# A change to a kernel

A Trainium2 kernel in Tile. Each change is traced through the code before it is run; then its result is given, and at the end why.

## The inputs

From the reference program:

~~~python
D_MODEL = 1024
BATCH = 1
SEQ = 1024
DEPTH = 2
N_CONV_LAYERS = DEPTH // 2
N_MLA_LAYERS = DEPTH - N_CONV_LAYERS
CONV_WIDTH = 3
V_HEAD_DIM = 128
N_HEADS = D_MODEL // V_HEAD_DIM
QK_NOPE_DIM = 128
QK_ROPE_DIM = 64
KV_LORA_RANK = D_MODEL // 4
Q_LORA_RANK = 3 * D_MODEL // 8
D_FF = -(-8 * D_MODEL // (3 * 256)) * 256
ROPE_THETA = 10000.0
RMS_EPS = 1e-6
Q_BLOCK = 128
kernel_name = "yoco_shortconv_mla_hybrid"
_drawn_inputs = setup_inputs
def setup_inputs(seed: int = 0) -> dict:
    key = jax.random.key(seed)
    ks = iter(jax.random.split(key, 32))
    f32 = jnp.float32
    res_scale = (2 * DEPTH) ** -0.5
    def w(shape, fan_in, extra=1.0):
        return jax.random.normal(next(ks), shape, f32) * (fan_in ** -0.5) * extra
    def gain(shape):
        return 1.0 + 0.02 * jax.random.normal(next(ks), shape, f32)
    na, nm = N_CONV_LAYERS, N_MLA_LAYERS
    x = jax.random.normal(next(ks), (BATCH, SEQ, D_MODEL), f32)
    positions = jnp.broadcast_to(jnp.arange(SEQ, dtype=jnp.int32), (BATCH, SEQ))
    return {
        "x": x,
        "positions": positions,
        "conv_norm_g": gain((na, D_MODEL)),
        "conv_w_in": w((na, D_MODEL, 3 * D_MODEL), D_MODEL),
        "conv_w": w((na, CONV_WIDTH, D_MODEL), CONV_WIDTH),
        "conv_w_out": w((na, D_MODEL, D_MODEL), D_MODEL, res_scale),
        "conv_ffn_norm_g": gain((na, D_MODEL)),
        "conv_ffn_w13": w((na, D_MODEL, 2 * D_FF), D_MODEL),
        "conv_ffn_w2": w((na, D_FF, D_MODEL), D_FF, res_scale),
        "kv_norm_g": gain((D_MODEL,)),
        "w_dkv": w((D_MODEL, KV_LORA_RANK + QK_ROPE_DIM), D_MODEL),
        "kv_latent_norm_g": gain((KV_LORA_RANK,)),
        "w_ukv": w((KV_LORA_RANK, N_HEADS * (QK_NOPE_DIM + V_HEAD_DIM)), KV_LORA_RANK),
        "mla_norm_g": gain((nm, D_MODEL)),
        "mla_w_dq": w((nm, D_MODEL, Q_LORA_RANK), D_MODEL),
        "mla_q_norm_g": gain((nm, Q_LORA_RANK)),
        "mla_w_uq": w((nm, Q_LORA_RANK, N_HEADS * (QK_NOPE_DIM + QK_ROPE_DIM)), Q_LORA_RANK),
        "mla_w_o": w((nm, N_HEADS * V_HEAD_DIM, D_MODEL), N_HEADS * V_HEAD_DIM, res_scale),
        "mla_ffn_norm_g": gain((nm, D_MODEL)),
        "mla_ffn_w13": w((nm, D_MODEL, 2 * D_FF), D_MODEL),
        "mla_ffn_w2": w((nm, D_FF, D_MODEL), D_FF, res_scale),
        "final_norm_g": gain((D_MODEL,)),
    }
def setup_inputs(seed=0):
    import zlib
    import numpy as np
    out = dict(_drawn_inputs(seed))
    spreads = {}
    factors = {'conv_norm_g': 3.21,
     'conv_ffn_norm_g': 6.997,
     'kv_norm_g': 8.0,
     'kv_latent_norm_g': 8.0,
     'mla_norm_g': 8.0,
     'mla_q_norm_g': 8.0,
     'mla_ffn_norm_g': 23.564,
     'final_norm_g': 8.724}
    for name, (base, spread) in spreads.items():
        noise = np.random.default_rng([zlib.crc32(name.encode()), seed]).standard_normal(out[name].shape)
        drawn = base * np.exp(spread * noise) if base else spread * noise
        out[name] = __import__('jax').numpy.asarray(drawn.astype(out[name].dtype))
    for name, factor in factors.items():
        out[name] = (out[name] * factor).astype(out[name].dtype)
    return out
~~~

## The kernel

This version passes the check below. Parts that the changes do not touch are left out, as marked.

~~~python
from contextlib import ExitStack
import numpy as np
import concourse.bass as bass
import concourse.tile as tile
from concourse import mybir
from concourse._compat import with_exitstack
F32 = mybir.dt.float32
F32R = mybir.dt.float32r
I32 = mybir.dt.int32
AF = mybir.ActivationFunctionType
ALU = mybir.AluOpType
AX = mybir.AxisListType
P = 128
S = 1024
D = 1024
KD = D // P
DFF = 2816
KF = DFF // P
H = 8
ROPE = 64
KVL = 256
QL = 384
EPS = 1e-6
SCALE = float((128 + ROPE) ** -0.5)
FMAX = float(np.finfo(np.float32).max)
GROUP = 3
SQ0 = 3
ATT_PS = (2, 4)
DEPTH = 2
NPT = 9
TC = {"schedule_with_timeline_sim": True}
def _parts(value, nparts, bits):
    out, rest = [], value
    for _ in range(nparts):
        e = np.floor(np.log2(abs(rest)))
        q = 2.0 ** (e - bits + 1)
        a = np.floor(rest / q) * q
        out.append(float(a))
        rest -= a
    return out
@with_exitstack
def trunk(ctx, tc, aps, out):
    nc = tc.nc
    A = aps
    const = ctx.enter_context(tc.tile_pool(name="const", bufs=1))
    slots = ctx.enter_context(tc.tile_pool(name="slots", bufs=1))
    phase = {}
    def enter(name):
        if "stack" in phase:
            phase["stack"].close()
        phase["stack"] = ExitStack()
        phase["pool"] = phase["stack"].enter_context(tc.tile_pool(name=name, bufs=1))
    def enter_psum(two, one):
        if "pstack" in phase:
            phase["pstack"].close()
        phase["pstack"] = ExitStack()
        phase["psum"] = phase["pstack"].enter_context(tc.tile_pool(name="ps", bufs=1, space=bass.MemoryType.PSUM))
        phase["ps"] = (two, one)
    small = ctx.enter_context(tc.tile_pool(name="small", bufs=2))
    dram = ctx.enter_context(tc.tile_pool(name="dram", bufs=1, space=bass.MemoryType.DRAM))
    NSLOT = 30
    def slot(name, dt=F32, shape=None):
        return slots.tile(shape or [P, S], dt, name=name, tag="act", bufs=NSLOT)
    tmp = lambda name, shape=None, dt=F32: slot(name, dt, shape)
    def raw_tile(name):
        return slots.tile([P, S], F32, name=name, tag="raw", bufs=5)
    def hi_tile(name):
        return slots.tile([P, S], F32R, name=name, tag="whi", bufs=4)
    def lo_tile(name):
        return slots.tile([P, S], F32R, name=name, tag="wlo", bufs=4)
    def pslot(name, tag, bufs, dt=F32, shape=None):
        return phase["pool"].tile(shape or [P, S], dt, name=name, tag=tag, bufs=bufs)
    def work(name, shape=None, dt=F32):
        return pslot(name, "t", 7, dt, shape or [P, S])
    def half_tile(name):
        return pslot(name, "u", 2, F32, [P, 512])
    def ps2(name):
        return phase["psum"].tile([P, S], F32, name=name, tag="ps2", bufs=phase["ps"][0])
    def ps1(name):
        return phase["psum"].tile([P, 512], F32, name=name, tag="ps1", bufs=phase["ps"][1])
    def move(dst, src):
        nc.gpsimd.dma_start(dst, src)
    def split(hi, lo, src, gain=None, eng=None):
        if gain is None:
            nc.scalar.copy(out=hi, in_=src)
            (eng or nc.vector).tensor_tensor(lo, src, hi.bitcast(F32), ALU.subtract)
        else:
            nc.scalar.activation(hi, src, AF.Copy, scale=gain)
            nc.vector.scalar_tensor_tensor(lo, src, gain, hi.bitcast(F32), ALU.mult, ALU.subtract)
    def weight(name, src, shape, parts=None):
        raw, hi, lo = raw_tile(name + "_raw"), lo_tile(name + "_hi"), lo_tile(name + "_lo")
        n = int(np.prod(shape[1:]))
        view = lambda t: t[:, :n].rearrange("p (k m) -> p k m", m=shape[2])
        if parts is not None:
            dst = raw[:, :n].rearrange("p (k h m) -> p k h m", k=parts[0], h=parts[1])
            for k in range(parts[0]):
                nc.sync.dma_start(dst[:, k], src[:, k])
        else:
            nc.sync.dma_start(view(raw), src)
        return raw, hi, lo, n, view
    def wsplit(name, src, shape, parts=None):
        raw, hi, lo, n, view = weight(name, src, shape, parts)
        split(hi[:, :n], lo[:, :n], raw[:, :n], eng=nc.gpsimd)
        return view(hi), view(lo)
    def halves_of(ps):
        return [ps[:, :512], ps[:, 512:]] if not isinstance(ps, list) else ps
    def gemm(ps, wh, wl, xh, xl, kc, first=True, last=True):
        ps = halves_of(ps)
        hs = [slice(0, 512), slice(512, S)]
        for i, k in enumerate(kc):
            st, en = first and i == 0, last and i == len(kc) - 1
            for q in range(2):
                nc.tensor.matmul(ps[q], lhsT=wh(k), rhs=xh(k)[:, hs[q]], start=st, stop=False)
            for q in range(2):
                nc.tensor.matmul(ps[q], lhsT=wh(k), rhs=xl(k)[:, hs[q]], start=False, stop=False)
            for q in range(2):
                nc.tensor.matmul(ps[q], lhsT=wl(k), rhs=xh(k)[:, hs[q]], start=False, stop=en)
    def three(ps, wh, wl, xh, xl, st, en):
        nc.tensor.matmul(ps, lhsT=wh, rhs=xh, start=st, stop=False)
        nc.tensor.matmul(ps, lhsT=wh, rhs=xl, start=False, stop=False)
        nc.tensor.matmul(ps, lhsT=wl, rhs=xh, start=False, stop=en)
    ident = const.tile([P, P], F32, name="ident")
    ones = const.tile([P, P], F32, name="ones")
    nc.vector.memset(ones, 1.0)
    vec = const.tile([P, P], F32, name="vec")
# ... lines 126 to 142 left out
    cmask = const.tile([P, P], F32, name="cmask")
    nc.gpsimd.dma_start(cmask, A["cmask"])
    def gcol(nm, k):
        return vec[:, col[nm] + k:col[nm] + k + 1]
    def square_acc(acc, src, first, new=tmp):
        if first:
            nc.scalar.activation(acc, src, AF.Square)
        else:
            sq = new("sq")
            nc.scalar.activation(sq, src, AF.Square)
            nc.vector.tensor_tensor(acc, acc, sq, ALU.add)
    def rsqrt(sums, nt, dim):
        var = small.tile([P, KD], F32, name="var")[:, :nt]
        nc.vector.tensor_scalar(var, sums, 1.0 / dim, EPS, ALU.mult, ALU.add)
        r = small.tile([P, KD], F32, name="r")[:, :nt]
        nc.scalar.activation(r, var, AF.Sqrt)
        nc.vector.reciprocal(r, r)
        e = small.tile([P, KD], F32, name="e")[:, :nt]
        nc.vector.tensor_tensor(e, r, r, ALU.mult)
        nc.vector.tensor_tensor(e, e, var, ALU.mult)
        nc.vector.tensor_scalar(e, e, -0.5, 1.5, ALU.mult, ALU.add)
        rs = small.tile([P, KD], F32, name="rs", bufs=3)[:, :nt]
        nc.vector.tensor_tensor(rs, r, e, ALU.mult)
        return rs
    def token_sums(blocks):
        sp = ps1("sp")
        for tb, parts in enumerate(blocks):
            for i, a in enumerate(parts):
                nc.tensor.matmul(sp[:, tb:tb + 1], lhsT=a, rhs=ones[:, 0:1], start=i == 0, stop=i == len(parts) - 1)
        return sp[:, :len(blocks)]
    def blocks_of(*tiles, n=4):
        return [[t[:, b * P:(b + 1) * P] for t in tiles] for b in range(n)]
    def diagonals(dg, rs, nt):
        nc.vector.tensor_tensor(dg[:, :nt * P].rearrange("p (a b) -> p a b", b=P),
                                ident.unsqueeze(1).broadcast_to([P, nt, P]),
                                rs.unsqueeze(2).broadcast_to([P, nt, P]), ALU.mult)
    def bcast(dg, n):
        out = []
        for q in range(n):
            rp = ps1("rp")
            nc.tensor.matmul(rp, lhsT=ones, rhs=dg[:, q * 512:(q + 1) * 512], start=True, stop=True)
            out.append(rp)
        return out
    def diag(new, sums, nt, dim=D):
        dg = new("dg")[:, :nt * P]
        diagonals(dg, rsqrt(sums, nt, dim), nt)
        return dg
    class Stream:
        def __init__(self):
            self.h = [None] * KD
            self.acc = None
    st = Stream()
    hd = dram.tile([KD, P, S], F32, name="hd")
    md = {"conv": dram.tile([KD, P, S], F32, name="md_conv")}
    for nm in ("f1", "f2"):
        md[nm] = dram.tile([7, KF // 2, P, 512], F32, name="md_" + nm)
        md[nm + "w"] = dram.tile([7, (KF // 2 + 1) // 2, P, S], F32, name="mw_" + nm)
    class Steps:
        def __init__(self):
            self.pe, self.pre, self.post = [], {}, {}
        def add(self, fn):
            self.pe.append(fn)
            return len(self.pe) - 1
        def before(self, n, *fns):
            self.pre.setdefault(max(n, 0), []).extend(fns)
        def after(self, n, *fns):
            self.post.setdefault(n, []).extend(fns)
        def run(self):
            end = max([len(self.pe)] + [n + 1 for n in (*self.pre, *self.post)])
            with tc.manual_schedule():
                for n in range(end):
                    for fn in self.pre.get(n, ()):
                        fn()
                    if n < len(self.pe):
                        self.pe[n]()
                    for fn in self.post.get(n, ()):
                        fn()
    class Operand:
        def __init__(self, gname):
            self.gname, self.raw, self.X, self.late = gname, {}, {}, []
        def block(self, f, t, kk, R):
            b = slot("xraw")
            for c in range(2):
                k = f * 4 + 2 * kk + c
                nc.vector.scalar_tensor_tensor(b[:, c * 512:(c + 1) * 512], st.h[k][:, t * 512:(t + 1) * 512],
                                               gcol(self.gname, k), R, ALU.mult, ALU.mult)
            self.raw.setdefault((f, t), {})[kk] = b
            return b
        def flush(self):
            while self.late:
                self.late.pop(0)()
        def part(self, name, kk, b):
            hi, lo = slot("xh", F32R), slot("xl", F32R)
            nc.scalar.copy(out=hi, in_=b)
            self.late.append(lambda: nc.vector.tensor_tensor(lo, b, hi.bitcast(F32), ALU.subtract))
            self.X.setdefault(name, {})[kk] = (hi, lo)
        def first(self, f, kk, R):
            b = self.block(f, 0, kk, R)
            self.flush()
            self.part((f, 0), kk, b)
        def sub(self, o, a, b):
            nc.vector.tensor_tensor(o, a, b, ALU.subtract)
        def second(self, new):
            B, T2 = self.raw, {}
            def t12(kk):
                self.flush()
                self.sub(B[0, 0][kk], B[0, 1][kk], B[0, 0][kk])
                T2[kk] = slot("xraw")
                self.sub(T2[kk], B[1, 1][kk], B[0, 0][kk])
                self.part("T2", kk, T2[kk])
            def t3(kk):
                self.sub(B[0, 1][kk], B[1, 1][kk], B[0, 1][kk])
                self.flush()
                self.part("T3", kk, B[0, 1][kk])
            def t1(kk):
                self.part("T1", kk, B[0, 0][kk])
            def t4(kk):
                self.sub(T2[kk], B[1, 0][kk], T2[kk])
                self.flush()
                self.part("T4", kk, T2[kk])
            def last(kk):
                self.part((1, 1), kk, B[1, 1][kk])
                self.flush()
            out = []
            for kk in range(2):
                out += [lambda kk=kk: (new(0, kk), self.flush()), lambda kk=kk: new(1, kk), lambda kk=kk: t12(kk)]
            return out + [lambda f=f, kk=kk: f(kk) for f in (t3, t1, t4, last) for kk in range(2)]
    class Quad:
        def __init__(self, wv, ca, cb, first, done):
            self.wv, self.ca, self.cb, self.first, self.done = wv, ca, cb, first, done
            self.W, self.bank = {}, {}
        def load(self, c):
            r = raw_tile("wr")
            nc.sync.dma_start(r.rearrange("p (k m) -> p k m", m=P), self.wv[:, :, c:c + P])
            return r
        def load_a(self):
            self.ra = self.load(self.ca)
        def load_b(self):
            self.rb = self.load(self.cb)
# ... lines 282 to 293 left out
        S1 = None
        def sums(self):
            self.S1 = half_tile("wsum")
            gt = nc.gpsimd.tensor_tensor
            a, b = self.ra, self.rb
            gt(self.S1, b[:, :512], b[:, 512:], ALU.add)
            gt(b[:, :512], a[:, :512], b[:, :512], ALU.subtract)
            gt(a[:, :512], self.S1, a[:, :512], ALU.subtract)
            gt(a[:, 512:], a[:, 512:], a[:, :512], ALU.subtract)
        def product(self, i, X):
            h, l, o = self.W[i]
            self.bank[i] = ps1("q")
            for c in range(4):
                xh, xl = X[c // 2]
                cs = slice(c % 2 * 512, c % 2 * 512 + 512)
                ws = slice(o + c * P, o + (c + 1) * P)
                three(self.bank[i], h[:, ws], l[:, ws], xh[:, cs], xl[:, cs], c == 0, c == 3)
        def evict(self, name):
            b = self.bank.pop(name)
            add = lambda o, a: nc.vector.tensor_tensor(o, b, a, ALU.add)
            if name == 1:
                self.C1 = work("c1")
                nc.scalar.copy(out=self.C1[:, 512:], in_=b)
            elif name == 2:
                add(self.C1[:, :512], self.C1[:, 512:])
                if self.first != AF.Copy:
                    nc.scalar.activation(self.C1[:, :512], self.C1[:, :512], self.first)
            elif name == 6:
                add(self.C1[:, 512:], self.C1[:, 512:])
            elif name == 7:
                self.C2 = work("c2")
                add(self.C2[:, :512], self.C1[:, 512:])
            elif name == 5:
                add(self.C2[:, 512:], self.C2[:, :512])
                add(self.C1[:, 512:], self.C1[:, 512:])
            elif name == 4:
                add(self.C2[:, :512], self.C2[:, :512])
            else:
                add(self.C1[:, 512:], self.C1[:, 512:])
                if self.first != AF.Copy:
                    nc.scalar.activation(self.C1[:, 512:], self.C1[:, 512:], self.first)
        def add(self, steps, op, name):
            n = steps.add(lambda: self.product(
                name, op.X[{1: (0, 0), 2: (1, 0), 6: "T2", 7: "T3", 5: "T1", 4: "T4", 3: (1, 1)}[name]]))
            steps.after(n, lambda: self.evict(name))
            if name == 3:
                steps.after(n + 1, lambda: self.done(self.C1, self.C2))
            return n
    FILL = 5
    def up(steps, quads, op):
# ... lines 344 to 360 left out
        for x in quads[2:]:
# ... lines 362 to 370 left out
            if m is None:
                m = n[x, 6] - 2
                steps.before(m - 9, x.load_a, x.load_b)
            steps.before(m - 3, x.sums)
            steps.before(n[x, 6] - 2, lambda x=x: x.pair(6, 3))
            steps.before(n[x, 7] - 2, lambda x=x: x.pair(7, 4))
            steps.before(n[x, 5] - 2, lambda x=x: x.pair(5))
        return n0
    def load_h(order):
        for n in order:
            st.h[n] = slot("h")
            nc.sync.dma_start(st.h[n], hd[n])
    def complete(n, t, final, keep=True):
        final(n, t)
        if t and keep:
            nc.sync.dma_start(hd[n], st.h[n])
    class Plain:
        def __init__(self, steps, wv, groups, x, final):
            self.ends = []
            for t in range(2):
                for cb in range(2):
                    self.product(steps, wv, groups, x, final, t, cb)
        def product(self, steps, wv, groups, x, final, t, cb):
            banks = []
            for g, ks in enumerate(groups):
                n, box = len(ks) * 512, {}
                def load(box=box, ks=ks, n=n):
                    box["raw"] = raw_tile("wp")[:, :n]
                    nc.sync.dma_start(box["raw"].rearrange("p (k m) -> p k m", m=512),
                                      wv[:, ks[0]:ks[-1] + 1, cb * 512:(cb + 1) * 512])
                def parts(box=box, n=n):
                    box["w"] = hi_tile("wp_hi")[:, :n], lo_tile("wp_lo")[:, :n]
                    split(*box["w"], box["raw"])
                for c in range(len(ks)):
                    def run(box=box, g=g, c=c, ks=ks):
                        if g == 0 and c == 0:
                            banks.extend(ps1("pl") for _ in range(4))
                        wh, wl = box["w"]
                        xh, xl = x.get(t, g, c)
                        for q in range(4):
                            ws = slice(c * 512 + q * P, c * 512 + (q + 1) * P)
                            three(banks[q], wh[:, ws], wl[:, ws], xh, xl, g == 0 and c == 0,
                                  g == len(groups) - 1 and c == len(ks) - 1)
                    s = steps.add(run)
                    if c == 0:
                        steps.before(s - 7, load)
                        steps.before(s - 2, parts)
                        if cb == 0:
                            x.prepare(steps, s, t, g)
            self.ends.append(s)
            def evict(q):
                n = cb * 4 + q
                hv = st.h[n][:, t * 512:(t + 1) * 512]
                nc.vector.tensor_tensor(hv, hv, banks[q], ALU.add)
                complete(n, t, final)
            for q in range(4):
                steps.after(s + (q if not (t and cb) else 0), lambda q=q: evict(q))
    class Streamed:
        def __init__(self, m, groups, start):
            self.m, self.groups, self.start, self.p = m, groups, start, {}
        def prepare(self, steps, s, t, g):
            box, ks = {}, self.groups[g]
            def load():
                box["x"] = slot("m")
                nc.sync.dma_start(box["x"].rearrange("p (k t) -> p k t", k=len(ks)),
                                  self.m[ks[0]:ks[-1] + 1, :, t * 512:(t + 1) * 512].rearrange("k p t -> p k t"))
            def parts():
                self.p[t, g] = slot("mh", F32R), slot("ml", F32R)
                split(*self.p[t, g], box["x"])
            steps.before(max(s - 8, self.start + 1) if g == len(self.groups) - 1 else s - 8, load)
            steps.before(s - 2, parts)
        def get(self, t, g, c):
            return [x[:, c * 512:(c + 1) * 512] for x in self.p[t, g]]
    class Kept:
        def __init__(self, O, groups):
            self.O, self.groups = O, groups
        def prepare(self, *a):
            pass
        def get(self, t, g, c):
            return [x[:, t * 512:(t + 1) * 512] for x in self.O[self.groups[g][c] - self.groups[0][0]]]
    SEVEN = (
        (((1, 0), (1, 1), 1), ((0, 0),), ((1, 0, 1), (1, 1, -1))),
# ... lines 453 to 459 left out
    LAST = {(1, 0): 2, (0, 0): 4, (0, 1): 5, (1, 1): 6}
    class Down:
        def __init__(self, steps, m, ws, nk, w, final, keep=True):
            self.m, self.ws, self.half, self.final, self.keep = m, ws, nk // 2, final, keep
            self.groups = [list(range(a, min(a + 2, self.half))) for a in range(0, self.half, 2)]
            self.wv = w.rearrange("(k p) n -> p k n", p=P)
            self.ends = []
            for i in range(7):
                self.product(steps, i)
        def product(self, steps, i):
            wb, mb, outs = SEVEN[i]
            banks = []
            for g, ks in enumerate(self.groups):
                n = len(ks) * 512
                box = {}
                def load_m(box=box, ks=ks, n=n):
                    box["m"] = slot("m")[:, :n]
                    nc.sync.dma_start(box["m"].rearrange("p (k t) -> p k t", t=512),
                                      self.m[i, ks[0]:ks[-1] + 1].rearrange("k p t -> p k t"))
                def load_w(box=box, g=g, ks=ks, n=n):
                    r = box["w"] = raw_tile("w2")[:, :n]
                    if len(wb) == 3:
                        nc.sync.dma_start(r, self.ws[i, g][:, :n])
                    else:
                        (cb, kb), = wb
                        k = kb * self.half + ks[0]
                        nc.sync.dma_start(r.rearrange("p (k m) -> p k m", m=512),
                                          self.wv[:, k:k + len(ks), cb * 512:(cb + 1) * 512])
                def parts(box=box, n=n):
                    for key in ("m", "w"):
                        hi, lo = hi_tile(key + "p_hi")[:, :n], lo_tile(key + "p_lo")[:, :n]
                        split(hi, lo, box[key])
                        box[key + "p"] = (hi, lo)
                for c, k in enumerate(ks):
                    def run(box=box, c=c, g=g, k=k):
                        if k == 0:
                            banks.extend(ps1("dn") for _ in range(4))
                        (mh, ml), (wh, wl) = box["mp"], box["wp"]
                        cs = slice(c * 512, (c + 1) * 512)
                        for q in range(4):
                            ws = slice(c * 512 + q * P, c * 512 + (q + 1) * P)
                            three(banks[q], wh[:, ws], wl[:, ws], mh[:, cs], ml[:, cs], k == 0, k == self.half - 1)
                    s = steps.add(run)
                    if c == 0:
                        if i == 0 and g == 0:
                            self.start = s
                            steps.before(s, lambda: load_h((4, 5, 6, 7, 0, 1, 2, 3)))
                        steps.before(max(s - 8, self.start + 2) if g == len(self.groups) - 1 else s - 8, load_m)
                        steps.before(s - 7, load_w)
                        steps.before(s - 2, parts)
            self.ends.append(s)
            todo = [(q, *o) for q in range(4) for o in outs]
            def evict(q, cb, t, sign):
                hv = st.h[cb * 4 + q][:, t * 512:(t + 1) * 512]
                nc.vector.tensor_tensor(hv, hv, banks[q], ALU.add if sign > 0 else ALU.subtract)
                if LAST[cb, t] == i:
                    complete(cb * 4 + q, t, self.final, self.keep)
            for j, o in enumerate(todo):
                steps.after(s + (j // 2 if i < 6 else 0), lambda o=o: evict(*o))
    class Norm:
        def __init__(self):
            self.sq = [[], []]
        def add(self, n, t):
            sq = work("nsq")[:, :512]
            nc.scalar.activation(sq, st.h[n][:, t * 512:(t + 1) * 512], AF.Square)
            a = self.sq[t]
            a.append(sq)
            if len(a) > 2 and not (t and n > 4):
                nc.vector.tensor_tensor(a[0], a[0], a.pop(1), ALU.add)
        def sums(self, t):
            return token_sums(blocks_of(*self.sq[t]))
    class Boundary:
        def __init__(self, gname):
            self.op, self.norm = Operand(gname), Norm()
        def first(self, steps, n, at):
            def R():
                self.R0 = work("R0")[:, :512]
                nc.scalar.copy(out=self.R0, in_=bcast(self.d, 1)[0])
            steps.before(n, lambda: setattr(self, "d", diag(half_tile, self.norm.sums(0), 4)))
            steps.before(n + 1, R)
            for m, (f, kk) in zip(at, ((0, 0), (0, 1), (1, 0), (1, 1))):
                steps.before(m, lambda f=f, kk=kk: self.op.first(f, kk, self.R0))
            steps.before(at[-1], self.op.flush)
        def second(self, steps, n):
            steps.before(n + 2, lambda: setattr(self, "d", diag(half_tile, self.norm.sums(1), 4)))
            steps.before(n + 4, lambda: setattr(self, "R1", bcast(self.d, 1)[0]))
            todo = self.op.second(lambda f, kk: self.op.block(f, 1, kk, self.R1))
            for m, fn in zip((4, 4, 5, 6, 7, 8, 9, 10, 11, 11, 12, 13, 14, 15), todo):
                steps.before(n + m, fn)
    x2 = A["x"].rearrange("a b c -> (a b) c")
    w_in = A["conv_w_in"].rearrange("a k n -> (a k) n").rearrange("(k p) n -> p k n", p=P)
    kept = {}
    def conv_pair(j):
        def done(c1, c2):
            nc.vector.tensor_tensor(c1, c1, c2, ALU.mult)
            cw = lambda k: gcol("conv_w", k * KD + j)
            c = slot("conv")
            nc.vector.tensor_scalar(c, c1, cw(2), None, ALU.mult)
            for k in (1, 2):
                nc.vector.scalar_tensor_tensor(c[:, k:], c1[:, :S - k], cw(2 - k), c[:, k:], ALU.mult, ALU.add)
            kept[j] = c
        return Quad(w_in, (KD + j) * P, (2 * KD + j) * P, AF.Copy, done)
    def gate_pair(j):
        def done(c1, c2):
            for i, c in ((j, c1), (j + 1, c2)):
                y = kept[i]
                nc.vector.tensor_tensor(y, y, c, ALU.mult)
                nc.sync.dma_start(md["conv"][i], y)
        return Quad(w_in, j * P, (j + 1) * P, AF.Copy, done)
    conv_quads = [f(*a) for j in range(0, KD, 2) for f, a in ((conv_pair, (j,)), (conv_pair, (j + 1,)), (gate_pair, (j,)))]
    steps = Steps()
    xt = [None] * KD
    xop = Operand("conv_norm_g")
    xs, xsum = {}, small.tile([P, KD], F32, name="xsum")
    def load_x(tb):
        xt[tb] = slot("xt")
        nc.sync.dma_start(xt[tb], x2[tb * P:(tb + 1) * P, :])
    def start():
        for tb in range(4):
            load_x(tb)
        conv_quads[0].load_a()
        for tb in range(4, KD):
            load_x(tb)
        st.h = [slot("h") for _ in range(KD)]
    def squares(hh):
        for tb in range(4 * hh, 4 * hh + 4):
            nc.scalar.activation(work("sq"), xt[tb], AF.Square, accum_out=xsum[:, tb:tb + 1])
        xs[hh] = rsqrt(xsum[:, 4 * hh:4 * hh + 4], 4, D)
    def gains():
        vps = ps1("vps")
        nc.tensor.transpose(vps[:, :r0], vrows[:r0, :], ident[:r0, :r0])
        nc.vector.tensor_copy(vec[:, :r0], vps[:, :r0])
    def scaled(hh):
        for tb in range(4):
            r, x = xs[hh][:, tb:tb + 1], xt[4 * hh + tb]
            if tb % 2:
                nc.scalar.activation(x, x, AF.Copy, scale=r)
            else:
                nc.vector.tensor_scalar(x, x, r, None, ALU.mult)
    def turn(pt, hh, tb, k):
        nc.tensor.transpose(pt[:, tb * P:(tb + 1) * P], xt[4 * hh + tb][:, k * P:(k + 1) * P], ident)
    def turned(hh):
        pts = [ps1("xps") for _ in range(KD)]
        for tb in range(4):
            for k in range(KD):
                turn(pts[k], hh, tb, k)
        return pts
    def chunk(hh, k):
        pt = ps1("xps")
        for tb in range(4):
            turn(pt, hh, tb, k)
        return pt
    def first_x():
        for k, pt in enumerate(turned(0)):
            nc.vector.tensor_copy(st.h[k][:, :512], pt)
        squares(0)
        gains()
        scaled(0)
    def first_parts():
# ... lines 619 to 632 left out
        xop.flush()
    def raw_x(ks):
        for k in ks:
            nc.scalar.copy(out=st.h[k][:, 512:], in_=chunk(1, k))
            nc.sync.dma_start(hd[k], st.h[k])
    def second_block(f, kk):
        b = slot("xraw")
        for c in range(2):
            k = f * 4 + 2 * kk + c
            nc.scalar.activation(b[:, c * 512:(c + 1) * 512], chunk(1, k), AF.Copy, scale=gcol("conv_norm_g", k))
        xop.raw.setdefault((f, 1), {})[kk] = b
# ... lines 644 to 650 left out
    for m, fn in zip((5, 5, 5, 6, 6, 7, 9, 10, 11, 11, 12, 13, 14, 15), xop.second(second_block)):
        steps.before(m, fn)
    def ffn_quads(w13, m):
        wv = w13.rearrange("a k n -> (a k) n").rearrange("(k p) n -> p k n", p=P)
        first = {}
        def store(i, j, t):
            nc.sync.dma_start(m[i, j], t)
        def one(j):
            def done(c1, c2):
                nc.vector.tensor_tensor(c1, c1, c2, ALU.mult)
                if j < KF // 2:
                    first[0] = c1
                    return
                j0, c0 = j - KF // 2, first.pop(0)
                (b00, b01), (b10, b11) = [(c[:, :512], c[:, 512:]) for c in (c0, c1)]
                store(0, j0, b00)
                store(1, j0, b11)
                s, tt = work("msum"), nc.vector.tensor_tensor
                tt(s[:, :512], b00, b11, ALU.add)
                store(3, j0, s[:, :512])
                tt(s[:, 512:], b10, b11, ALU.add)
                store(4, j0, s[:, 512:])
                s = work("msum")
                tt(s[:, :512], b01, b11, ALU.subtract)
                store(5, j0, s[:, :512])
                tt(b10, b10, b00, ALU.subtract)
                store(2, j0, b10)
                tt(b01, b00, b01, ALU.add)
                store(6, j0, b01)
            return Quad(wv, j * P, DFF + j * P, AF.Silu, done)
        return [one(j + f) for j in range(KF // 2) for f in (0, KF // 2)]
    def weight_sums(steps, n0, w, out):
        wv, half = w.rearrange("(k p) n -> p k n", p=P), KF // 2
        todo = [(i, g) for i in range(7) if len(SEVEN[i][0]) == 3 for g in range((half + 1) // 2)]
        for j, (i, g) in enumerate(todo):
            ks, box = list(range(2 * g, min(2 * g + 2, half))), {}
            def load(i=i, ks=ks, box=box):
                box["t"] = []
                for cb, kb in SEVEN[i][0][:2]:
                    t = slot("ws")[:, :len(ks) * 512]
                    k = kb * half + ks[0]
                    nc.sync.dma_start(t.rearrange("p (k m) -> p k m", m=512),
                                      wv[:, k:k + len(ks), cb * 512:(cb + 1) * 512])
                    box["t"].append(t)
            def add(i=i, box=box):
                a, b = box["t"]
                nc.gpsimd.tensor_tensor(a, a, b, ALU.add if SEVEN[i][0][2] > 0 else ALU.subtract)
            def store(i=i, g=g, ks=ks, box=box):
                nc.sync.dma_start(out[i, g][:, :len(ks) * 512], box["t"][0])
            n = n0 + 20 + 9 * j // 2
# ... lines 701 to 708 left out
    pl = Plain(steps, kp(flat(A["conv_w_out"])), pairs(0, KD), Streamed(md["conv"], pairs(0, KD), n0), bd.norm.add)
# ... lines 710 to 714 left out
    rd = dram.tile([2, P, S], F32, name="rd")
    def tables(hh):
        ts, box = slice(hh * 512, (hh + 1) * 512), {}
# ... lines 718 to 721 left out
        lim = 3.1415925
        def load():
            a, b = slot("rot"), slot("rot")
            box.update(ang=a[:, :512], k1=a[:, 512:], k2=b[:, :512], x=b[:, 512:])
            if hh == 0:
                nc.sync.dma_start(invf, A["invf"])
            nc.sync.dma_start(box["x"].bitcast(I32), A["positions"][:, ts].broadcast_to([P, 512]))
        def begin():
            nc.vector.tensor_copy(box["ang"], box["x"].bitcast(I32))
            nc.vector.tensor_scalar(box["ang"], box["ang"], invf, None, ALU.mult)
        def rnd(k, f):
            nc.vector.tensor_scalar(box[k], box["ang"], f, magic, ALU.mult, ALU.add)
            nc.vector.tensor_scalar(box[k], box[k], -magic, None, ALU.add)
        def sub(k, part):
            nc.vector.scalar_tensor_tensor(box["ang"], box[k], -part, box["ang"], ALU.mult, ALU.add)
# ... lines 737 to 752 left out
    invf = const.tile([P, 1], F32, name="invf")
    st.xh, st.xl = [None] * KD, [None] * KD
# ... lines 755 to 774 left out
    def parts_done(n, t):
        if n >= 4 and t:
            raw_parts(n, t)
    dn = Down(steps, md["f1"], md["f1w"], KF, flat(A["conv_ffn_w2"]), parts_done)
    e = dn.ends
    for j, fn in enumerate(tables(0) + tables(1)):
# ... lines 781 to 787 left out
    class Latent:
        def __init__(self, wsrc, gname, eng, dup=False):
            self.wsrc, self.gname, self.eng, self.dup = wsrc, gname, eng, dup
        def load(self):
            self.raw = raw_tile("wlat")
            self.m = ROPE if self.dup else P
            nc.sync.dma_start(self.raw[:, :KD * self.m].rearrange("p (k m) -> p k m", m=self.m), self.wsrc)
        def gain(self):
            g = vec[:, col[self.gname]:col[self.gname] + KD].unsqueeze(2)
            v = self.raw[:, :KD * self.m].rearrange("p (k m) -> p k m", m=self.m)
            self.eng.tensor_tensor(v, v, g.broadcast_to([P, KD, self.m]), ALU.mult)
        def parts(self):
            hi, lo = self.hi, self.lo = hi_tile("wl_hi"), lo_tile("wl_lo")
            if not self.dup:
                return split(hi, lo, self.raw, eng=self.eng)
            w4 = self.raw[:, :512].rearrange("p (k q f) -> p k q f", q=2, f=32)
            hv = hi.rearrange("p (k q r f) -> p k q r f", q=2, r=2, f=32)
            lv = lo.rearrange("p (k q r f) -> p k q r f", q=2, r=2, f=32)
            for r in range(2):
                for q in range(2):
                    split(hv[:, :, q, r, :], lv[:, :, q, r, :], w4[:, :, q, :], eng=self.eng)
        def run(self, kk):
            if kk == 0:
                self.ps = [ps1("ps_l"), ps1("ps_l")]
            for k in (2 * kk, 2 * kk + 1):
                ws = slice(k * P, (k + 1) * P)
                for q in range(2):
                    ts = slice(q * 512, (q + 1) * 512)
                    three(self.ps[q], self.hi[:, ws], self.lo[:, ws], st.xh[k][:, ts], st.xl[k][:, ts], k == 0, k == KD - 1)
        def prepare(self, steps, s):
            steps.before(s - 9, self.load)
            steps.before(s - 6, self.gain)
            steps.before(s - 3, self.parts)
    V, G = nc.vector, nc.gpsimd
# ... lines 822 to 835 left out
    def r_sums():
        a = rsq["acc"]
        b = blocks_of(a, n=KD)
        for tb in range(4):
            b[4 + tb] += [sq[:, tb * P:(tb + 1) * P] for sq in rsq["late"]]
        lat["d"] = diag(work, token_sums(b), KD)
    def r_bcast():
        lat["R"] = work("R")
        for q, rp in enumerate(bcast(lat["d"], 2)):
            nc.scalar.copy(out=lat["R"][:, q * 512:(q + 1) * 512], in_=rp)
    def lat_evict(x):
        x.t = slot("lat")
        for q in range(2):
            c = slice(q * 512, (q + 1) * 512)
            nc.vector.tensor_tensor(x.t[:, c], x.ps[q], lat["R"][:, c], ALU.mult)
        x.sq = work("lsq")
        nc.scalar.activation(x.sq, x.t, AF.Square)
    def lat_sums(xs_, dim):
        lat["d"] = diag(work, token_sums(blocks_of(*[x.sq for x in xs_], n=KD)), KD, dim)
    def lat_bcast():
        lat["R2"] = bcast(lat["d"], 2)
    def lat_part(x, gname, i, new):
        for q, rp in enumerate(lat["R2"]):
            c = slice(q * 512, (q + 1) * 512)
            nc.vector.tensor_tensor(x.t[:, c], x.t[:, c], rp, ALU.mult)
        x.p = new(0), new(1)
        split(*x.p, x.t, gcol(gname, i))
    def cq_tile(i):
        return slots.tile([P, S], F32R, name="cq", tag="raw", bufs=5)
# ... lines 865 to 878 left out
    def kr_evict():
        kr_t["t"] = slot("krt")
        for q in range(2):
            c = slice(q * 512, (q + 1) * 512)
            nc.vector.tensor_tensor(kr_t["t"][:, c], kr_.ps[q], lat["R"][:, c], ALU.mult)
# ... lines 884 to 892 left out
    def rope(dst, src):
        cosT, sinT = rot["cos"], rot["sin"]
        t = tmp("rt")
        nc.vector.tensor_tensor(t[0:64], src[64:128], sinT[64:128], ALU.mult)
        nc.vector.tensor_tensor(t[64:128], src[0:64], sinT[0:64], ALU.mult)
        nc.vector.tensor_tensor(dst, src, cosT, ALU.mult)
        nc.gpsimd.tensor_tensor(dst, dst, t, ALU.add)
# ... lines 900 to 903 left out
    KH, KL = slot("KH", F32R), slot("KL", F32R)
# ... lines 905 to 911 left out
    od = dram.tile([H, 2, P, S], F32R, name="od")
    Kt, Vt, Qt = {}, {}, {}
    def make_k(h):
        wh, wl = wsplit("wk", w_ukv[:, :, h, 0:P], [P, 2, P])
        ps = ps2("ps_k")
        gemm(ps, lambda k: wh[:, k, :], lambda k: wl[:, k, :], lambda k: ch[k], lambda k: cl[k], range(2))
        kh, kl = slot("kh", F32R), slot("kl", F32R)
        split(kh, kl, ps)
        Kt[h] = (kh, kl)
    def make_v(h):
        wh, wl = wsplit("wv", w_ukv[:, :, h:h + 2, P:2 * P], [P, 2, 2 * P], (2, 2))
# ... lines 923 to 936 left out
    def make_q(h):
        wh, wl = wsplit("wqn", w_uq[:, :, h, 0:P], [P, 3, P])
        ps = ps2("ps_q")
        gemm(ps, lambda k: wh[:, k, :], lambda k: wl[:, k, :], lambda k: qh[k], lambda k: ql[k], range(3))
        a, b = slot("qnh", F32R), slot("qnl", F32R)
        split(a, b, ps)
        Qt.setdefault(h, {}).update(h=a, l=b)
# ... lines 944 to 948 left out
        ps = ps2("ps_q")
# ... lines 950 to 962 left out
    def scores(K, Q, qb):
        kw = (qb + 1) * P
        ps = ps2("ps_s") if kw > 512 else ps1("ps_s1")
# ... lines 966 to 972 left out
        mx = small.tile([P, 1], F32, name="mx", bufs=4)
# ... lines 974 to 976 left out
        rsum = small.tile([P, 1], F32, name="rsum", bufs=4)
# ... lines 978 to 981 left out
    def pv(V, i, pa, pb, h):
        nb = 2 * i + 2
        o = ps1("ps_pv")
        PT = []
        for kb in range(0, nb, 2):
            pt = hi_tile("pt")
# ... lines 988 to 1025 left out
    def load_o(k, hi, lo):
        move(hi, od[k, 0])
        move(lo, od[k, 1])
        return hi, lo
# ... lines 1030 to 1050 left out
    for h in range(H):
# ... lines 1052 to 1057 left out
        else:
            r_ = lambda: slot("oth", F32R)
            O0 = [load_o(k, r_(), r_() if k < 3 else cq_tile(4 - k)) for k in range(5)]
            O1 = [load_o(5, r_(), r_())] + [Od[6], Od[7]]
            jobs = [lambda n=n: project_o(O0, 0, (n,)) for n in range(KD)]
# ... lines 1063 to 1077 left out
    steps = Steps()
    bd = Boundary("mla_ffn_norm_g")
    pl = Plain(steps, kp(flat(A["mla_w_o"])), pairs(5, H), Kept(O1, pairs(5, H)), bd.norm.add)
    e = pl.ends
    bd.first(steps, e[1] + 4, (e[1] + 5, e[1] + 6, e[1] + 6, e[1] + 7))
    bd.second(steps, e[3] + 1)
    n0 = up(steps, ffn_quads(A["mla_ffn_w13"], md["f2"]), bd.op)
    weight_sums(steps, n0, flat(A["mla_ffn_w2"]), md["f2w"])
    fnorm = Norm()
    def finish(n, t):
        fnorm.add(n, t)
        hv = st.h[n][:, t * 512:(t + 1) * 512]
        if t and n >= 4:
            nc.vector.tensor_scalar(hv, hv, gcol("final_norm_g", n), None, ALU.mult)
        else:
            nc.scalar.activation(hv, hv, AF.Copy, scale=gcol("final_norm_g", n))
    rows, turns = {}, {}
    def out_rows(t):
        rows[t] = rsqrt(fnorm.sums(t), 4, D)
    def out_turn(tb, q):
        pt = turns[tb, q] = ps1("fps")
        for k in range(4):
            nc.tensor.transpose(pt[:, k * P:(k + 1) * P], st.h[4 * q + k][:, tb * P:(tb + 1) * P], ident)
    def out_store(tb, q):
        o, r = work("o")[:, :512], rows[tb // 4][:, tb % 4:tb % 4 + 1]
        pt = turns.pop((tb, q))
        if (tb + q) % 2 == 0:
            nc.scalar.activation(o, pt, AF.Copy, scale=r)
        else:
            nc.vector.tensor_scalar(o, pt, r, None, ALU.mult)
        nc.sync.dma_start(out[tb * P:(tb + 1) * P, q * 512:(q + 1) * 512], o)
    dn = Down(steps, md["f2"], md["f2w"], KF, flat(A["mla_ffn_w2"]), finish, keep=False)
    e = dn.ends
    steps.before(e[4] + 5, lambda: out_rows(0))
    for tb in range(4):
        for q in range(2):
            steps.before(e[4] + 6 + 2 * tb + q, lambda tb=tb, q=q: (out_turn(tb, q), out_store(tb, q)))
    for tb in range(4, KD):
        steps.before(e[6] - 6 + tb - 4, lambda tb=tb: out_turn(tb, 0))
    late = [lambda tb=tb: out_turn(tb, 1) for tb in range(4, KD)]
    stores = [lambda tb=tb, q=q: out_store(tb, q) for q in range(2) for tb in range(4, KD)]
    steps.after(e[6], lambda: out_rows(1), *late, *stores)
    steps.run()
    phase["stack"].close()
    phase["pstack"].close()
_INS = ["x", "positions", "conv_norm_g", "conv_w_in", "conv_w", "conv_w_out", "conv_ffn_norm_g", "conv_ffn_w13",
        "conv_ffn_w2", "kv_norm_g", "w_dkv", "kv_latent_norm_g", "w_ukv", "mla_norm_g", "mla_w_dq", "mla_q_norm_g",
        "mla_w_uq", "mla_w_o", "mla_ffn_norm_g", "mla_ffn_w13", "mla_ffn_w2", "final_norm_g"]
def _constants():
    i = np.arange(P)
    return {
        "ident": np.eye(P, dtype=np.float32),
        "cmask": np.where(i[None, :] <= i[:, None], FMAX, -FMAX).astype(np.float32),
        "invf": np.tile((10000.0 ** (-np.arange(0, ROPE, 2) / ROPE)).astype(np.float32), 4).reshape(P, 1),
    }
def kernel(**inputs):
# ... lines 1134 to 1137 left out
    for name, a in [(n, inputs[n]) for n in _INS] + list(_constants().items()):
        a = np.ascontiguousarray(a)
        arrays[f"in_{name}_dram"] = a
        aps[name] = nc.dram_tensor(f"in_{name}_dram", a.shape, mybir.dt.from_np(a.dtype), kind="ExternalInput").ap()
    out = nc.dram_tensor("out_0_dram", (1, S, D), F32, kind="ExternalOutput").ap()
# ... lines 1143 to 1147 left out
~~~

## The check

Each version is built for the chip and then run in the instruction-level simulator with its race detector on. The run must end, and the outputs must be finite and agree with the reference within bounds. A version can fail by a data race, a semaphore race, a deadlock, NaN or inf, wrong values, a read of memory that it has not written, or a refusal by the build. The simulator fills memory that was never written with NaN and refuses most reads of bytes that still belong to an earlier tile. Tile gives a tile its slot at its first write; tiles of one tag take their slots in the order in which the code first writes them, while other ready work may be reordered; a deadlock over slots is found when the kernel is built.

## Change 1, to the kernel above

~~~diff
--- before.py
+++ after.py
@@ -391,7 +391,7 @@
                 for cb in range(2):
                     self.product(steps, wv, groups, x, final, t, cb)
         def product(self, steps, wv, groups, x, final, t, cb):
-            banks = []
+            banks, tail = [], []
             for g, ks in enumerate(groups):
                 n, box = len(ks) * 512, {}
                 def load(box=box, ks=ks, n=n):
@@ -401,22 +401,26 @@
                 def parts(box=box, n=n):
                     box["w"] = hi_tile("wp_hi")[:, :n], lo_tile("wp_lo")[:, :n]
                     split(*box["w"], box["raw"])
+                def one(c, q, box=box, g=g, ks=ks):
+                    if not banks:
+                        banks.extend(ps1("pl") for _ in range(4))
+                    wh, wl = box["w"]
+                    xh, xl = x.get(t, g, c)
+                    ws = slice(c * 512 + q * P, c * 512 + (q + 1) * P)
+                    three(banks[q], wh[:, ws], wl[:, ws], xh, xl, g == 0 and c == 0,
+                          g == len(groups) - 1 and c == len(ks) - 1)
+                s = len(steps.pe)
+                steps.before(s - 7, load)
+                steps.before(s - 2, parts)
+                if cb == 0:
+                    x.prepare(steps, s, t, g)
+                if t and cb and g >= len(groups) - 2:
+                    tail += [lambda q, c=c, one=one: one(c, q) for c in range(len(ks))]
+                    continue
                 for c in range(len(ks)):
-                    def run(box=box, g=g, c=c, ks=ks):
-                        if g == 0 and c == 0:
-                            banks.extend(ps1("pl") for _ in range(4))
-                        wh, wl = box["w"]
-                        xh, xl = x.get(t, g, c)
-                        for q in range(4):
-                            ws = slice(c * 512 + q * P, c * 512 + (q + 1) * P)
-                            three(banks[q], wh[:, ws], wl[:, ws], xh, xl, g == 0 and c == 0,
-                                  g == len(groups) - 1 and c == len(ks) - 1)
-                    s = steps.add(run)
-                    if c == 0:
-                        steps.before(s - 7, load)
-                        steps.before(s - 2, parts)
-                        if cb == 0:
-                            x.prepare(steps, s, t, g)
+                    s = steps.add(lambda c=c, one=one: [one(c, q) for q in range(4)])
+            for q in range(4 if tail else 0):
+                s = steps.add(lambda q=q: [fn(q) for fn in tail])
             self.ends.append(s)
             def evict(q):
                 n = cb * 4 + q
@@ -424,7 +428,7 @@
                 nc.vector.tensor_tensor(hv, hv, banks[q], ALU.add)
                 complete(n, t, final)
             for q in range(4):
-                steps.after(s + (q if not (t and cb) else 0), lambda q=q: evict(q))
+                steps.after(s - 3 + q if tail else s + q, lambda q=q: evict(q))
     class Streamed:
         def __init__(self, m, groups, start):
             self.m, self.groups, self.start, self.p = m, groups, start, {}
@@ -468,7 +472,7 @@
                 self.product(steps, i)
         def product(self, steps, i):
             wb, mb, outs = SEVEN[i]
-            banks = []
+            banks, tail = [], []
             for g, ks in enumerate(self.groups):
                 n = len(ks) * 512
                 box = {}
@@ -490,23 +494,27 @@
                         hi, lo = hi_tile(key + "p_hi")[:, :n], lo_tile(key + "p_lo")[:, :n]
                         split(hi, lo, box[key])
                         box[key + "p"] = (hi, lo)
-                for c, k in enumerate(ks):
-                    def run(box=box, c=c, g=g, k=k):
-                        if k == 0:
-                            banks.extend(ps1("dn") for _ in range(4))
-                        (mh, ml), (wh, wl) = box["mp"], box["wp"]
-                        cs = slice(c * 512, (c + 1) * 512)
-                        for q in range(4):
-                            ws = slice(c * 512 + q * P, c * 512 + (q + 1) * P)
-                            three(banks[q], wh[:, ws], wl[:, ws], mh[:, cs], ml[:, cs], k == 0, k == self.half - 1)
-                    s = steps.add(run)
-                    if c == 0:
-                        if i == 0 and g == 0:
-                            self.start = s
-                            steps.before(s, lambda: load_h((4, 5, 6, 7, 0, 1, 2, 3)))
-                        steps.before(max(s - 8, self.start + 2) if g == len(self.groups) - 1 else s - 8, load_m)
-                        steps.before(s - 7, load_w)
-                        steps.before(s - 2, parts)
+                def one(c, q, box=box, ks=ks):
+                    if not banks:
+                        banks.extend(ps1("dn") for _ in range(4))
+                    k = ks[c]
+                    (mh, ml), (wh, wl) = box["mp"], box["wp"]
+                    cs, ws = slice(c * 512, (c + 1) * 512), slice(c * 512 + q * P, c * 512 + (q + 1) * P)
+                    three(banks[q], wh[:, ws], wl[:, ws], mh[:, cs], ml[:, cs], k == 0, k == self.half - 1)
+                s = len(steps.pe)
+                if i == 0 and g == 0:
+                    self.start = s
+                    steps.before(s, lambda: load_h((4, 5, 6, 7, 0, 1, 2, 3)))
+                steps.before(max(s - 8, self.start + 2) if g == len(self.groups) - 1 else s - 8, load_m)
+                steps.before(s - 7, load_w)
+                steps.before(s - 2, parts)
+                if i == 6 and g >= len(self.groups) - 2:
+                    tail += [lambda q, c=c, one=one: one(c, q) for c in range(len(ks))]
+                    continue
+                for c in range(len(ks)):
+                    s = steps.add(lambda c=c, one=one: [one(c, q) for q in range(4)])
+            for q in range(4 if tail else 0):
+                s = steps.add(lambda q=q: [fn(q) for fn in tail])
             self.ends.append(s)
             todo = [(q, *o) for q in range(4) for o in outs]
             def evict(q, cb, t, sign):
@@ -515,7 +523,7 @@
                 if LAST[cb, t] == i:
                     complete(cb * 4 + q, t, self.final, self.keep)
             for j, o in enumerate(todo):
-                steps.after(s + (j // 2 if i < 6 else 0), lambda o=o: evict(*o))
+                steps.after(s - 3 + o[0] if tail else s + j // 2, lambda o=o: evict(*o))
     class Norm:
         def __init__(self):
             self.sq = [[], []]
@@ -524,7 +532,7 @@
             nc.scalar.activation(sq, st.h[n][:, t * 512:(t + 1) * 512], AF.Square)
             a = self.sq[t]
             a.append(sq)
-            if len(a) > 2 and not (t and n > 4):
+            if len(a) > 1:
                 nc.vector.tensor_tensor(a[0], a[0], a.pop(1), ALU.add)
         def sums(self, t):
             return token_sums(blocks_of(*self.sq[t]))
@@ -541,10 +549,10 @@
                 steps.before(m, lambda f=f, kk=kk: self.op.first(f, kk, self.R0))
             steps.before(at[-1], self.op.flush)
         def second(self, steps, n):
-            steps.before(n + 2, lambda: setattr(self, "d", diag(half_tile, self.norm.sums(1), 4)))
-            steps.before(n + 4, lambda: setattr(self, "R1", bcast(self.d, 1)[0]))
+            steps.before(n + 1, lambda: setattr(self, "d", diag(half_tile, self.norm.sums(1), 4)))
+            steps.before(n + 3, lambda: setattr(self, "R1", bcast(self.d, 1)[0]))
             todo = self.op.second(lambda f, kk: self.op.block(f, 1, kk, self.R1))
-            for m, fn in zip((4, 4, 5, 6, 7, 8, 9, 10, 11, 11, 12, 13, 14, 15), todo):
+            for m, fn in zip((3, 3, 4, 5, 6, 7, 8, 9, 10, 10, 11, 12, 13, 14), todo):
                 steps.before(n + m, fn)
     x2 = A["x"].rearrange("a b c -> (a b) c")
     w_in = A["conv_w_in"].rearrange("a k n -> (a k) n").rearrange("(k p) n -> p k n", p=P)
@@ -1087,16 +1095,15 @@
     def finish(n, t):
         fnorm.add(n, t)
         hv = st.h[n][:, t * 512:(t + 1) * 512]
-        if t and n >= 4:
-            nc.vector.tensor_scalar(hv, hv, gcol("final_norm_g", n), None, ALU.mult)
-        else:
-            nc.scalar.activation(hv, hv, AF.Copy, scale=gcol("final_norm_g", n))
+        nc.scalar.activation(hv, hv, AF.Copy, scale=gcol("final_norm_g", n))
     rows, turns = {}, {}
     def out_rows(t):
         rows[t] = rsqrt(fnorm.sums(t), 4, D)
-    def out_turn(tb, q):
-        pt = turns[tb, q] = ps1("fps")
-        for k in range(4):
+    def out_turn(tb, q, ks=range(4)):
+        if (tb, q) not in turns:
+            turns[tb, q] = ps1("fps")
+        pt = turns[tb, q]
+        for k in ks:
             nc.tensor.transpose(pt[:, k * P:(k + 1) * P], st.h[4 * q + k][:, tb * P:(tb + 1) * P], ident)
     def out_store(tb, q):
         o, r = work("o")[:, :512], rows[tb // 4][:, tb % 4:tb % 4 + 1]
@@ -1114,9 +1121,9 @@
             steps.before(e[4] + 6 + 2 * tb + q, lambda tb=tb, q=q: (out_turn(tb, q), out_store(tb, q)))
     for tb in range(4, KD):
         steps.before(e[6] - 6 + tb - 4, lambda tb=tb: out_turn(tb, 0))
-    late = [lambda tb=tb: out_turn(tb, 1) for tb in range(4, KD)]
+    late = [lambda tb=tb, ks=ks: out_turn(tb, 1, ks) for ks in (range(3), (3,)) for tb in range(4, KD)]
     stores = [lambda tb=tb, q=q: out_store(tb, q) for q in range(2) for tb in range(4, KD)]
-    steps.after(e[6], lambda: out_rows(1), *late, *stores)
+    steps.after(e[6], *late[:4], lambda: out_rows(1), *late[4:], *stores)
     steps.run()
     phase["stack"].close()
     phase["pstack"].close()
~~~

### Trace

1. The hunks in order.
   - `Plain.product`: `run` becomes `one(c, q)`. For `t and cb` the last two groups go to `tail`, which runs as four steps, one per bank q. Tags ps1, whi, wlo, raw.
   - `Plain` evictions: `s - 3 + q` when there is a tail, else `s + q`.
   - `Down.product`: the same shape, with the tail only for i == 6. Tags ps1, act, raw, whi, wlo.
   - `Down` evictions: `s - 3 + o[0]` with a tail, else `s + j // 2`.
   - `Norm.add`: always folds into `a[0]` (tag t).
   - `Boundary.second`: every offset is one step earlier.
   - `finish`: scaling is always on ScalarE.
   - `out_turn`: takes `ks` and can be called twice on one bank.
   - The final `steps.after`: `*late[:4]` moves before `out_rows(1)`.

2. `Plain` indices. `s = len(steps.pe)` is the number that the next `steps.add` returns, so loads and parts keep their distance for ordinary groups. For `pairs(5, H)` the groups are taken as [5,6],[7]. At t=1, cb=1 both are in the tail, both load at s-7 and both split at s-2. Closures: `one` has box, g, ks as defaults and `tail` binds c and one, so no late binding. For q=0 the tail runs g=0 c=0, g=0 c=1, g=1 c=0. Start is set only on the first and end only on the last. Each bank keeps one complete group.

3. `Plain` evictions. After four tail steps s is the index of the q=3 step, so `s - 3 + q` is exactly the step that finished bank q. `banks[q]` is read after its last matmul in code order, and Tile adds the wait. For the other products the evictions stay at s+q. The next product's four banks plus the four old ones make eight. Closed.

4. `Boundary.second` one step earlier. `sums(1)` runs before step e[3]+2, because callers pass e[3]+1 and the new offset is 1. The last eviction is in post[e[3]], as q=3 gives s-3+3. `complete` calls `final`, which adds the square. All t=1 sums are therefore traced before `token_sums`. The operand work moves along with R1: R1 is set before n+3 and the first block is also at n+3, registered afterwards. Closed.

5. `Norm.add`. Squares for n at t: the first is kept, and each later one is added into `a[0]` and popped. After eight calls there is one tile holding the sum of eight. `blocks_of(*self.sq[t])` then gives one part per block, with start and stop both true. Values are the same sum. Closed.

6. `Down` product 6. KF // 2 = 11, so the groups are [0,1],[2,3],[4,5],[6,7],[8,9],[10]. Groups 4 and 5 are the tail. Eight ordinary steps run, e5+1 to e5+8, then tail steps e5+9 to e5+12, so e[6] = e5+12. For q=0 the tail runs k=8, 9, 10, and stop falls at k == 10. The start k=0 is in an ordinary step. `if not banks` allocates four tiles at k=0.

7. Do the tail's weight parts fit in four whi slots? Both `parts` come before step s-2 = e5+7 and write 2+2 whi tiles and as many wlo tiles. Group 3, used in steps e5+7 and e5+8, still holds two of each. Group 4 takes the two free ones, and group 5 waits for the matmuls of e5+8. Those matmuls need only group 3's parts, written earlier on ScalarE and VectorE. No cycle arises. Product 5's last evictions precede this: even with eight of them, j // 2 ends at e5+3. Closed.

8. PSUM in the last phase. A `ps1` tile is [P, 512] F32, 2 KiB, one bank. The Trainium skill's PSUM page gives 8 banks per partition, so ps1 can have at most eight buffers. Line `enter_psum` for this phase is not printed, but eight is the ceiling whatever it says. Product 6 holds four dn banks.

9. `out_turn(tb, 0)` for tb = 4..7 comes before steps e[6]-6 to e[6]-3. Each allocates one `fps`: four banks. With the four dn banks open that is 8 of 8. Their inputs st.h[0..3] at t=1 are finished by product 5 (`LAST` of (0, 1) is 5). These four are read only by `out_store(tb, 0)` with tb ≥ 4, and those calls are in `stores`.

10. Post of e[6] in order: the q=3 evictions were registered in the constructor and run first. The four dn banks are then free, leaving four fps tiles held. Next come `*late[:4]`. The comprehension is `for ks in (range(3), (3,)) for tb in range(4, KD)`, so the first four are tb = 4,5,6,7 with ks = range(3). `(tb, 1) not in turns` holds each time, so `ps1("fps")` is called four times and first written by the transposes. That is banks 5 to 8. All eight now hold fps tiles with readers still to come.

11. Next is `out_rows(1)`: `fnorm.sums(1)` calls `token_sums`, which takes `sp = ps1("sp")`. This is a ninth live tile of the tag. Could any of the eight be released before it? Each one's last reader is `o = pt * r` in `out_store`, and r is `rows[tb // 4]` = `rows[1]` for tb 4..7. `rows[1]` is the result of `rsqrt` over `sp`. So sp's slot waits for an out_store, and every out_store waits for sp.

12. Could an order other than code order avoid it? Tiles of one tag are first written in code order, and the section is under `tc.manual_schedule()`. sp therefore cannot be taken before the q=1 fps tiles. Could the `rows[0]` stores release something? Those belong to tb 0..3, whose fps tiles were already stored and are not among the eight.

13. Comparison with the old order: `out_rows(1)` came first, with four fps tiles and sp making five. The q=1 tiles then reached nine on the fourth one, but sp was released once `tensor_scalar` had read it, without needing any store. The cycle is new, produced by moving `late[:4]` ahead.

14. Remaining places. The second `out_turn(tb, 1, (3,))` writes columns 384 to 511 of the existing bank, and st.h[7] is scaled before it. `nc.scalar.activation` with Copy and a [P, 1] scale in SBUF is legal. Neither adds a fault.

15. Weighing: steps 2 to 7 close. Steps 8 to 12 give a cycle over ps1 slots that timing cannot avoid: eight fps tiles wait for rows[1], and rows[1] needs a ninth bank. The forecast is a slot deadlock, found when the kernel is built.

Verdict before the run: it deadlocks (chance of passing: 3 in 100).

### Result

The version deadlocked.

~~~text
DeadlockException: Deadlock detected!
Tile sp_17251 (needed by I-17252, InstMatmult from kernel.py::171) is waiting for a slot of tag 'ps1' of pool 'ps' (bufs=8); all of that tag's slots are held by fps_17107, fps_17140, fps_17157, fps_17174, fps_17235, fps_17239, fps_17243, fps_17247.
If the tiles on a line above must be live at the same time, raise bufs= for their tag or give some of them another tag.
  line 1150, in kernel: with tile.TileContext(nc, **TC) as tc:
~~~

## Trying a fix

Steps 9 to 12 found this: sp_17251 is the ninth tile; fps_17107 to fps_17174 belong to q = 0, fps_17235 to fps_17247 to q = 1. A repair must leave `out_rows(1)` one of the eight slots, so only three of `late` may precede it.

~~~diff
--- before.py
+++ after.py
@@ -1124,5 +1124,5 @@
     late = [lambda tb=tb, ks=ks: out_turn(tb, 1, ks) for ks in (range(3), (3,)) for tb in range(4, KD)]
     stores = [lambda tb=tb, q=q: out_store(tb, q) for q in range(2) for tb in range(4, KD)]
-    steps.after(e[6], *late[:4], lambda: out_rows(1), *late[4:], *stores)
+    steps.after(e[6], *late[:3], lambda: out_rows(1), *late[3:], *stores)
     steps.run()
     phase["stack"].close()
~~~

Four q = 0 tiles, three q = 1 tiles and sp make eight. The fourth q = 1 tile then waits only for the `tensor_scalar` in `rsqrt` that reads sp, which needs no store, so the cycle is gone. `late[3:]` still finishes every bank before `stores`. The remaining risk is a fault elsewhere in the change that the build's stop concealed, such as wrong operands in a tail; the indices recounted there close. Chance of passing: 91 in 100.

The patched version passed the check.

The run confirms that the moved fourth tile ends the deadlock and that the patched version passes the check; it was not run on a chip. The patch cures the fault. It gives up the early turn of tb = 7 alone, whose first three transposes now follow `out_rows(1)`; the other three turns stay early. The limit of three named above holds for new q = 1 tiles, not for entries of `late`: a `ks = (3,)` entry that follows the `range(3)` entry of the same tb writes into a bank already held and takes no slot. The remaining hunks were checked only together, so none is proven alone.

## Why change 1 failed

The rule is that tiles of one tag are first written in code order and a slot frees only after its tile's last access, here a read; the setting states the order, and the Trainium skill's PSUM page gives the ceiling of eight banks. Before the change `out_rows(1)` came first, so its `sp` was the fifth live tile and could be released without any store.

On a chip. The build stops while the instructions are being ordered, so no program exists and nothing reaches a chip.

The trace in hindsight. The forecast was right. Step 11 decided it by tying both `sp` and every store to `rows[1]`, and step 12 closed the escape by order. Step 8 left the bufs of this phase to the eight-bank ceiling, since the `enter_psum` call is left out; the message settles it. Steps 2 and 4 lean on left-out lines for `pairs` and for the first boundary's `second` call, and step 7's eight evictions for product 5 on left-out `SEVEN` entries. The patched version keeps all the other hunks and passes, so together they stand in this check.

To carry over. When work that fills tiles of a tag is moved ahead of a statistic that their last readers need, and that statistic takes a tile of the same tag, count the tag's live tiles at the moment the statistic asks for its own tile, and check that a slot is free then or that one of them can be released without that statistic.
